# A change to a kernel

A Trainium2 kernel in raw Bass. Each change is traced through the code before it is run; then its result is given, and at the end why.

## The inputs

From the reference program:

~~~python
D_MODEL = 1024
BATCH = 1
SEQ = 512
DEPTH = 2
GRID_W = 64
CTX_LEN = 256
N_MIXERS = 2
N_ATTN_LAYERS = (DEPTH + N_MIXERS - 1) // N_MIXERS
N_RET_LAYERS = DEPTH // N_MIXERS
HEAD_DIM = 64
N_HEADS = D_MODEL // HEAD_DIM
N_KV_HEADS = N_HEADS // 4
GQA_GROUP = N_HEADS // N_KV_HEADS
WINDOW = 128
ATTN_BLOCK = 128
ATTN_PROJ = (N_HEADS + 2 * N_KV_HEADS) * HEAD_DIM
RET_HEADS = D_MODEL // 256
RET_QK_DIM = D_MODEL // RET_HEADS
RET_V_DIM = 2 * D_MODEL // RET_HEADS
RET_VWIDTH = 2 * D_MODEL
RET_CHUNK = 128
RET_PROJ = 2 * D_MODEL + 2 * RET_VWIDTH
D_FF = -(-8 * D_MODEL // (3 * 256)) * 256
ROPE_BASE = 10000.0
EPS = 1e-6
NEG_INF = -1e30
N_GROUPS = 4
GROUP_W = D_MODEL // N_GROUPS
HEADS = 4
HEAD_DIM_2 = GROUP_W // HEADS
CHUNK = 128
DIFF_QK = HEAD_DIM_2 // 2
ROT_HALF = DIFF_QK // 2
ROPE_THETA = 10000.0
Q_BLOCK = 128
D_FF_2 = 2816
G_AU, G_AV, G_BX, G_BB, G_BC, G_CF, G_DQ, G_DK, G_DV = range(9)
IN_COLS = 9 * GROUP_W
KV_COL0 = G_DK * GROUP_W
def setup_inputs(seed=0):
    out = dict(first_inputs(seed))
    for name, value in second_inputs(seed + 1).items():
        if name != "x":
            out[name + "_2"] = value
    return out
def setup_inputs(seed=0):
    import zlib
    import numpy as np
    out = dict(_drawn_inputs(seed))
    spreads = {}
    factors = {'norm1_g': 6.986,
     'norm2_g': 5.839,
     'attn_q_norm': 8.0,
     'attn_k_norm': 8.0,
     'attn_sink': 8.0,
     'ret_gn_g': 8.0,
     'norm1_g_2': 5.331,
     'norm2_g_2': 26.606,
     'gmlp_bs_2': 64.0,
     'lambda_q1_2': 41.89,
     'lambda_k1_2': 5.937,
     'lambda_q2_2': 119.643,
     'lambda_k2_2': 8.0,
     'subln_g_2': 200.0,
     'final_g_2': 23.787,
     'gmlp_ws_2': 2.704}
    for name, (base, spread) in spreads.items():
        noise = np.random.default_rng([zlib.crc32(name.encode()), seed]).standard_normal(out[name].shape)
        drawn = base * np.exp(spread * noise) if base else spread * noise
        out[name] = jnp.asarray(drawn.astype(out[name].dtype))
    for name, factor in factors.items():
        out[name] = (out[name] * factor).astype(out[name].dtype)
    return out
~~~

## The kernel

This version passes the check below. Parts that the changes do not touch are left out, as marked.

~~~python
from contextlib import ExitStack
import concourse.bass as bass
from concourse import mybir
import numpy as np
ALU = mybir.AluOpType
ACT = mybir.ActivationFunctionType
F32 = mybir.dt.float32
F32R = mybir.dt.float32r
BF16 = mybir.dt.bfloat16
AX = mybir.AxisListType.X
P = 128
D = 1024
KT = D // P
S = 512
L = 256
T = S + L
# ... lines 17 to 21 left out
NA = 6 * D // 512
A0 = 4
# ... lines 24 to 26 left out
ALL = ((0, S, 0), (S, T, 1))
# ... lines 28 to 40 left out
    def up(self, name, event, by=1):
        h = self.handle(name)
        self.n[name] += by
        self.values[name, event] = self.n[name]
        return h, by
# ... lines 46 to 48 left out
def plan_units():
    units, first = [], {}
    def add(key, tensor, indices, n):
        first[key] = len(units)
        units.extend((tensor, i, n) for i in indices)
# ... lines 54 to 67 left out
class Memory:
# ... lines 69 to 72 left out
        self.HH = t("HH", [P, KT, T], F32R)
        self.HL = t("HL", [P, KT, T], F32R)
# ... lines 75 to 89 left out
        self.PS = [ctx.enter_context(nc.psum_tensor(f"PS{b}", [P, 1024], F32)) for b in range(4)]
# ... lines 91 to 124 left out
        self.RI = t("RI", [P, T])
    def attention(self):
        t = self.tile
# ... lines 128 to 133 stand in the diff
        self.aRI = t("aRI", [P, T])
        self.aT2 = t("aT2", [P, S])
        self.aKF = t("aKF", [P, T])
        self.aCOS = t("aCOS", [P, S])
        self.aSIN = t("aSIN", [P, S])
        self.aBD = t("aBD", [P, P])
# ... lines 140 to 146 stand in the diff
        self.aMK = t("aMK", [P, 5 * P])
        self.aSK = t("aSK", [P, 16])
        self.aNM = t("aNM", [P, 16])
# ... lines 150 to 199 left out
def bank(ps, m):
    return ps[m // 2][:, 512 * (m % 2):512 * (m % 2) + 512]
def flat(t, a, b):
# ... lines 203 to 208 stand in the diff
    if b > 3:
        return [0, 1]
    return [1 + b] * (b > 0) + [2 + b, 0, 1] + [3 + b] * (b < 3)
def runs(tiles):
    out = []
    for at, k in enumerate(tiles):
        if out and out[-1][2] == 1 and k == out[-1][1] + 1:
            out[-1] = (out[-1][0], out[-1][1], 2)
        else:
            out.append((at, k, 1))
# ... lines 219 to 221 left out
def ada_slots():
    at, v = {}, 0
    for ch in range(CH):
        for j in range(FC):
            at["up", ch, j] = (v, v + 1)
            v += 2
        if ch == 0:
            for m in range(NV - 2 * FT):
                at["down", ch, m] = (v,)
                v += 1
    return at
def tensor_program(PE, M, on, FIRST):
    PS, HH, HL, WH, WL = M.PS, M.HH, M.HL, M.WH, M.WL
    def product(u, dst, src, nk, segs, after=None, ready=None):
        PE.wait_ge(*on("w_lo", u))
        if after:
            PE.wait_ge(*on(*after))
        hi, lo = src
        for k in range(nk):
            if ready:
                PE.wait_ge(*on(ready[0], (*ready[1:], k)))
            for i, (w, h) in enumerate(((WH, hi), (WH, lo), (WL, hi))):
                for a, b, _ in segs:
                    mm = PE.matmul(dst[:, a:b], w[u % 2][:, k * P:(k + 1) * P], h[:, k, a:b],
                                   start=(k == 0 and i == 0), stop=(k == nk - 1 and i == 2))
        mm.then_inc(*on.up("product", u))
    def product_pair(u, dst, segs, ready):
        for v in range(2):
            PE.wait_ge(*on("w_lo", u + v))
        for k in range(KT):
            PE.wait_ge(*on(ready[0], (*ready[1:], k)))
            for v in range(2):
                for i, (w, h) in enumerate(((WH, HH), (WH, HL), (WL, HH))):
                    for a, b, _ in segs:
                        mm = PE.matmul(dst[v][:, a:b], w[(u + v) % 2][:, k * P:(k + 1) * P], h[:, k, a:b],
# ... lines 257 to 263 stand in the diff
            if ready and m == tiles[0]:
# ... lines 265 to 271 stand in the diff
            PE.wait_ge(*on(f"ada_load{half}", (l, nb)))
            if half == 0 and before is not None:
                PE.wait_ge(*on("ada_copied", before))
            for q in range(4):
                mm = PE.matmul(M.acc[32 * q:32 * q + 32, :], M.CAC[:, l // 2, 4 * half + q, :], buf[half][:, q, :],
                               start=(half == 0), stop=(half == 1))
            mm.then_inc(*on.up("ada_sum", (l, nb, half)))
    def ada_turn(l, nb, ev):
# ... lines 280 to 283 left out
        mm.then_inc(*on.up("ada_turned", (l, nb)))
    def before_part(l, nb):
        return (l, nb - 1) if nb else (l - 1, NA - 1) if l else None
    def mean_square(tag, segs, summed):
        if summed:
            for i, t in enumerate((M.WK[2], M.WK[1])):
# ... lines 290 to 308 left out
    def feed_forward(l):
        segs = segments(l)
        gate = "gate_taken" if l < 2 else "gate_taken_conv"
        for ch in range(CH):
            up, down = FIRST["up", l, ch], FIRST["down", l, ch]
            for j in range(FC):
# ... lines 315 to 324 left out
                product(up + 2 * j, PS[0], (HH, HL), KT, segs, free[0])
                product(up + 2 * j + 1, PS[1], (HH, HL), KT, segs, free[1])
            for m in range(KT):
                after = (None, ("up_taken", (l, (ch + 1) * FC - 1)), (gate, (l, (ch + 1) * FC - 1)))[m] if m < 3 else \
                    ("x_down", (l, ch, m - 2))
                product(down + m, PS[m % 2 if m else 2], (M.DH, M.DL), FC, segs, after, ("d_lo", l, ch) if m == 0 else None)
# ... lines 331 to 356 stand in the diff
                b, n = i // 16, i % 16
                kh, ps = M.aK[:, 2 * (n // 8) + n % 2, :, :], PS[n % 2]
                if n == 0:
# ... lines 360 to 362 left out
                for at, k, count in runs(keys(b)):
                    for f in range(2):
                        mm = PE.matmul(ps[:, at * P:(at + count) * P], M.aQS[b % 2][:, n, :], kh[:, f, k * P:(k + count) * P],
                                       start=f == 0, stop=f == 1)
                mm.then_inc(*on.up("a_scores", i))
            i = step - LAG
            if 0 <= i < HEADS:
# ... lines 370 to 375 stand in the diff
                    mm = PE.transpose(PS[2][:, k * P:(k + 1) * P], M.aP[i % 4][:, k * P:(k + 1) * P], M.aID[:, :])
                mm.then_inc(*on.up("a_transposed", i))
            i = step - LAG - 2
            if i >= 0 and i % 2 == 0:
# ... lines 380 to 385 stand in the diff
                for k, kt in enumerate(tiles):
                    for g in range(2):
                        v0 = (2 * (t // 4) + g) * 64
                        mm = PE.matmul(out[64 * g:64 * g + 64, :], M.aV[:, kt, v0:v0 + 64], M.aPT[(i + g) % 4][:, k * P:(k + 1) * P],
                                       start=(k == 0), stop=(k == len(tiles) - 1))
                mm.then_inc(*on.up("a_values", i // 2))
    def retention():
        vb = [bank(PS, m) for m in range(6)]
        for h in range(4):
# ... lines 395 to 398 left out
            else:
                product(u, PS[0], (HH, HL), KT, IMG, after)
                product(u + 1, PS[1], (HH, HL), KT, IMG)
            product(u + 2, PS[2], (HH, HL), KT, ALL)
            product(u + 3, PS[3], (HH, HL), KT, ALL)
            for e in range(2):
                product(u + 4 + e, PS[e][:, 512:1024], (HH, HL), KT, IMG)
# ... lines 406 to 439 left out
            PE.wait_ge(*on("rms", ("r", h)))
            PE.wait_ge(*on("r_gate", (h, 3)))
            for n in range(4):
                half = n % 2
# ... lines 444 to 455 left out
    def mixers(l):
# ... lines 457 to 468 left out
        PE.wait_ge(*on("table", f"mixers{l}"))
# ... lines 470 to 509 left out
        for b in range(3 if n > S else 2):
            nm, k0 = (6, 0) if b < 2 else (2, S)
# ... lines 512 to 546 left out
        last = 2 if n > S else 1
        for t in range(2):
            PE.wait_ge(*on("o_squared", (l, t)))
            PE.wait_ge(*on("d_out", (l, last, 1)))
            PE.wait_ge(*on("d_turned", (l, last, 7)))
# ... lines 552 to 574 left out
def scalar_program(AC, M, on, FIRST, UNITS):
    PS, X, HH, MOD = M.PS, M.X, M.HH, M.MOD
    COPY, SQUARE, IDENT, EXP = ACT.Copy, ACT.Square, ACT.Identity, ACT.Exp
    def refill(u):
        if u >= len(UNITS):
            return
        n = UNITS[u][2]
        AC.wait_ge(*on(f"load{u % 2}", u))
        if u > 1:
            AC.wait_ge(*on("product", u - 2))
        AC.activation(M.WH[u % 2][:, 0:n], M.WR[u % 2][:, 0:n], COPY).then_inc(*on.up("w_hi", u))
    def ada_copy(l, nb, ev):
        AC.wait_ge(*on("ada_sum", (l, nb, 1)))
        if nb:
            AC.wait_ge(*on("ada_turned", (l, nb - 1)))
        AC.activation(ev, M.acc, COPY).then_inc(*on.up("ada_copied", (l, nb)))
    def rsqrt(tag, dst, var, tmp, ready):
        AC.wait_ge(*on(*ready))
        AC.activation(dst, var, ACT.Abs_reciprocal_sqrt, bias=M.EPSC[:, 0:1]).then_inc(*on.up("rsqrt", tag))
        AC.wait_ge(*on("rsqrt", tag))
        AC.activation(tmp, dst, SQUARE, scale=0.5 ** 0.5).then_inc(*on.up("rsqrt_half", tag))
# ... lines 596 to 627 left out
    def feed_forward(l, ada, tag):
# ... lines 629 to 631 left out
        if ada is not None:
            AC.wait_ge(*on("cb_load", ada))
            AC.activation(M.CB[:, :, :], M.CB[:, :, :], ACT.Silu).then_inc(*on.up("cb", ada))
        for ch in range(CH):
            up, down = FIRST["up", l, ch], FIRST["down", l, ch]
            for j in range(FC):
# ... lines 638 to 644 left out
                else:
                    AC.activation(SG[:, 0:n], PS[0][:, 0:n], COPY, scale=M.CW[:, l - 2, jj, 1:2]).then_inc(*on.up("conv_mid", (l, jj)))
# ... lines 647 to 650 left out
                AC.activation(M.DH[:, j, 0:n], HF[:, 0:n], COPY).then_inc(*on.up("d_hi", (l, jj)))
            for m in range(KT):
                refill(down + m + 2)
                if ch == CH - 1 and tag:
                    AC.wait_ge(*on("x_down", (l, ch, m)))
                    if tag == "2a" and m == 0:
                        AC.wait_ge(*on("x_load", 1))
                    if m > 1:
                        AC.wait_ge(*on("square_summed", (tag, m - 2)))
# ... lines 660 to 679 stand in the diff
            AC.activation(dst, raw[:, S:T], COPY).then_inc(*on.up("rope_ctx", n))
            if n < 8:
                continue
            AC.wait_ge(*on("rope", n))
            AC.wait_ge(*on("rope_ctx", n))
            for g in range(2):
                own, other = slice(64 * g, 64 * g + 64), slice(64 - 64 * g, 128 - 64 * g)
                kg = M.aK[:, 2 * half + g, :, :]
# ... lines 688 to 709 stand in the diff
                w = len(keys(b)) * P
                AC.wait_ge(*on("a_max", i))
                AC.wait_ge(*on("a_sink", i))
# ... lines 713 to 716 left out
            i = step - LAG - 3
            if i >= 0 and i % 2 == 0:
                b, t = i // 16, i % 16 // 2
                if t % 4 == 3:
# ... lines 721 to 733 stand in the diff
            u = FIRST["ret"] + 16 * h
            for i in range(4):
                refill(u + 2 + i)
            AC.wait_ge(*on("product", u + 3))
            for a in range(2):
                AC.activation(M.rK[:, a, S:T], PS[2 + a][:, S:T], COPY).then_inc(*on.up("rK_ctx", (h, a)))
# ... lines 740 to 751 left out
            for m in (0, 2, 4):
                AC.activation(M.rV[:, m, :], vb[m], COPY).then_inc(*on.up("rV", (h, m)))
            for e in range(4):
                d = PS[2 - e // 2][:, 512 * (e % 2):512 * (e % 2) + 512]
                AC.wait_ge(*on("r_values", (h, e)))
                AC.activation(M.rO[:, e, :], d, COPY).then_inc(*on.up("r_copied", (h, e)))
# ... lines 758 to 767 left out
            for e in range(4):
                AC.wait_ge(*on("y", (h, e)))
                AC.activation(M.rYH[:, e, :], M.rO[:, e, :], COPY).then_inc(*on.up("y_hi", (h, e)))
# ... lines 771 to 778 left out
    def mixers(l):
# ... lines 780 to 786 left out
        for m in range(nt):
            AC.activation(M.AV[:, m, :], bank(PS, m)[:, 0:L], ACT.Gelu_apprx_tanh).then_inc(*on.up("av_gelu", (l, m)))
        AC.wait_ge(*on("lambda_dots", l))
        AC.activation(M.LAM[:, 0:2], M.LAM[:, 0:2], EXP).then_inc(*on.up("lambda_exp", l))
        for i in range(12):
            refill(u + 4 + i)
            AC.wait_ge(*on("product", u + 2 + i))
            AC.activation(Z[:, i, 0:n], PS[i % 2][:, 0:n], COPY).then_inc(*on.up("z_copied", (l, i)))
        refill(u + 16)
        AC.wait_ge(*on("product", u + 14))
        AC.activation(M.DK[:, 0, :], PS[0][:, 0:T], COPY).then_inc(*on.up("z_copied", (l, 12)))
# ... lines 798 to 800 left out
        for q, t in enumerate((T1, T2)):
            mm = nt // 2
            AC.activation(t[:, 0:mm * L], flat(M.AV, q * mm, (q + 1) * mm), SQUARE).then_inc(*on.up("av_squared", (l, q)))
# ... lines 804 to 806 left out
        AC.activation(M.DK[:, 1, :], PS[1][:, 0:T], COPY).then_inc(*on.up("z_copied", (l, 13)))
        for v in range(2):
            refill(u + 18 + v)
            AC.wait_ge(*on("conv_product", (l, v)))
            AC.activation(T2[:, 0:n], T1[:, 0:n], COPY, scale=M.SW[:, v, 1:2]).then_inc(*on.up("sconv_mid", (l, v)))
        AC.wait_ge(*on("product", u + 17))
        for m in range(6):
            AC.activation(M.DV[:, m, :], bank(PS, m)[:, 0:L], COPY).then_inc(*on.up("dv_copied", (l, m)))
        def features(ms):
            for i, m in enumerate(ms):
                AC.wait_ge(*on("dft_features", (l, m)))
                AC.activation(M.Y[:, i, :, :], PS[i % 2][:, :].rearrange("p (t d) -> p t d", t=2)[:, :, 0:2 * P],
                              COPY).then_inc(*on.up("dft_copied", (l, m)))
        features(range(4))
        AC.wait_ge(*on("sconv", (l, 1)))
        for t, zt in ((0, 0), (1, 1), (2, 4), (3, 5)):
            AC.activation(HH[:, t, 0:n], Z[:, zt, 0:n], COPY).then_inc(*on.up("mix_hi", (l, t)))
        for t in range(2):
            AC.wait_ge(*on("dft_tokens", (l, 0, t)))
            AC.activation(HH[:, 4 + t, 0:S], PS[2 + t][:, 0:S], COPY).then_inc(*on.up("mix_hi", (l, 4 + t, 0) if n > S else (l, 4 + t)))
        if n > S:
            features((4, 5))
            for t in range(2):
                AC.wait_ge(*on("dft_tokens", (l, S, t)))
                AC.activation(HH[:, 4 + t, S:T], PS[2 + t][:, S:T], COPY).then_inc(*on.up("mix_hi", (l, 4 + t)))
        for b in range(3 if n > S else 2):
            nm = 6 if b < 2 else 2
            w = nm * P
            for step in range(8 + 3):
# ... lines 836 to 846 left out
                if 0 <= i < 8:
# ... lines 848 to 850 left out
                    AC.activation(M.dPT[i % 2][:, 0:nm, :], PS[2][:, 0:w].rearrange("p (a b) -> p a b", b=P),
                                  COPY).then_inc(*on.up("d_turned", (l, b, i)))
                i = step - 3
                if 0 <= i < 8 and i % 4 == 3:
# ... lines 855 to 857 left out
                    AC.activation(M.OD[:, :, a:a + P], PS[3][:, 512 * q:512 * q + 2 * P].rearrange("p (t q) -> p t q", t=2),
                                  COPY).then_inc(*on.up("d_out", (l, b, q)))
        last = 2 if n > S else 1
        N = [*M.dP[0], M.dP[1][0]]
        AC.wait_ge(*on("d_out", (l, last, 1)))
        for t in range(2):
            AC.activation(N[t][:, 0:n], M.OD[:, t, 0:n], SQUARE).then_inc(*on.up("o_squared", (l, t)))
        for t in range(2):
            rsqrt(("o", l, t), N[2 + t][:, 0:n], PS[2 + t][:, 0:n], N[t][:, 0:n], ("o_square_sum", (l, t)))
            AC.wait_ge(*on("o_scaled", (l, t)))
            AC.activation(HH[:, 6 + t, 0:n], M.OD[:, t, 0:n], COPY).then_inc(*on.up("mix_hi", (l, 6 + t)))
# ... lines 869 to 872 left out
    AC.activation(M.LT[0], M.LT[1], EXP, scale=-1.0).then_inc(*on.up("decay_exp", 0))
# ... lines 874 to 877 left out
    AC.wait_ge(*on("ada_turned", (0, A0 - 1)))
# ... lines 879 to 900 left out
def vector_program(VE, M, on, FIRST, UNITS):
    PS, X, HH, HL, MOD, SCL = M.PS, M.X, M.HH, M.HL, M.MOD, M.SCL
    def refill(u):
        if u >= len(UNITS):
            return
        n = UNITS[u][2]
        VE.wait_ge(*on("w_hi", u))
        VE.tensor_tensor(M.WL[u % 2][:, 0:n], M.WR[u % 2][:, 0:n], M.WH[u % 2][:, 0:n].bitcast(F32),
                         ALU.subtract).then_inc(*on.up("w_lo", u))
# ... lines 910 to 912 left out
    def ada_finish(l, part, v0, v1):
        VE.wait_ge(*on("ada_turned", (l, v1 // 4 - 1)))
# ... lines 915 to 920 left out
        for which in range(2):
# ... lines 922 to 942 left out
    def newton(tag, dst, var, tmp):
        VE.wait_ge(*on("rsqrt_half", tag))
        step(VE.scalar_tensor_tensor(tmp, var, EPS, tmp, ALU.add, ALU.mult), ("newton", tag))
        VE.scalar_tensor_tensor(dst, tmp, 1.5, dst, ALU.subtract, ALU.mult, reverse0=True).then_inc(*on.up("rms", tag))
        VE.wait_ge(*on("rms", tag))
# ... lines 948 to 983 left out
    def feed_forward(l, ada):
# ... lines 985 to 988 left out
        if ada is not None:
            VE.wait_ge(*on("cb", ada))
        for ch in range(CH):
            up, down = FIRST["up", l, ch], FIRST["down", l, ch]
            for j in range(FC):
# ... lines 994 to 1005 left out
                    ada_tiles(ada, slots["up", ch, j][:1])
# ... lines 1007 to 1015 left out
                if ada is not None:
                    ada_tiles(ada, slots["up", ch, j][1:])
            for m in range(KT):
# ... lines 1019 to 1024 left out
                if ada is not None:
                    ada_tiles(ada, slots.get(("down", ch, m), ()))
                if ada is not None and ch == CH - 1 and m == 0:
                    ada_bias(ada)
    def attention():
# ... lines 1030 to 1038 stand in the diff
            VE.wait_ge(*on("q_normed", n))
# ... lines 1040 to 1047 stand in the diff
            VE.tensor_tensor(dst, T1, M.aT2[:, :], ALU.add).then_inc(*on.up("rope", n))
            if n == 7:
                ada_finish(0, 2, 4 * A0, NV)
            if n < 8:
                continue
            VE.wait_ge(*on("rope", n))
            for g in range(2):
                own, other = slice(64 * g, 64 * g + 64), slice(64 - 64 * g, 128 - 64 * g)
                kg = M.aK[:, 2 * half + g, :, :]
                for i, (a, b) in enumerate(((0, L), (L, T))):
                    hi = kg[own, 0, a:b].bitcast(F32)
# ... lines 1059 to 1084 stand in the diff
                w = len(keys(b)) * P
                VE.wait_ge(*on("a_scores", i))
                m0 = P if b == 0 or b > 3 else 0
                if i > 3:
                    VE.wait_ge(*on("a_transposed", i - 4))
                VE.tensor_tensor_reduce(M.aP[i % 4][:, 0:w], PS[n % 2][:, 0:w], M.aMK[:, m0:m0 + w], -0.125,
                                        M.aSK[:, n:n + 1], ALU.add, ALU.min, M.aNM[:, n:n + 1]).then_inc(*on.up("a_max", i))
            i = at - 1
            if 0 <= i < HEADS:
                b, n = i // 16, i % 16
                w = len(keys(b)) * P
                VE.wait_ge(*on("a_exp", i))
                step(VE.reciprocal(M.aRSM[:, n:n + 1], M.aRSM[:, n:n + 1]), ("a_sum", i))
                VE.tensor_scalar(M.aP[i % 4][:, 0:w], M.aP[i % 4][:, 0:w], M.aRSM[:, n:n + 1], None,
# ... lines 1099 to 1105 stand in the diff
                    o = slice(t - 3, t + 1)
                    VE.wait_ge(*on("o_hi", (b, t // 4)))
                    VE.tensor_tensor(HL[:, o, b * P:(b + 1) * P], bank(PS, 6 + t // 4).rearrange("p (a b) -> p a b", b=P),
                                     HH[:, o, b * P:(b + 1) * P].bitcast(F32), ALU.subtract).then_inc(*on.up("o_lo", (b, t // 4)))
    def retention():
        vb = [bank(PS, m) for m in range(6)]
        T1, T2, DC, TMP, DS = M.rAT[:, 0, :], M.rAT[:, 1, :], M.rDC[:, :], M.rTMP, M.rDS
        VE.wait_ge(*on("table", "retention"))
        VE.memset(M.rON[:, :], 1.0 / 512).then_inc(*on.up("step", "rON"))
        def rope(h, what, pa, pb, dst):
# ... lines 1116 to 1118 left out
            step(VE.tensor_tensor(dst[:, 0, 0:S], T1, T2, ALU.subtract), ("r3", e))
            step(VE.tensor_tensor(T1, pa[:, 0:S], M.rSIN[:, :], ALU.mult), ("r4", e))
            step(VE.tensor_tensor(T2, pb[:, 0:S], M.rCOS[:, :], ALU.mult), ("r5", e))
            VE.tensor_tensor(dst[:, 1, 0:S], T1, T2, ALU.add).then_inc(*on.up("r_rope", e))
        for h in range(4):
# ... lines 1124 to 1177 left out
            for n in range(4):
                half = n % 2
# ... lines 1180 to 1186 left out
    def mixers(l):
# ... lines 1188 to 1194 left out
        VE.wait_ge(*on("table", f"mixers{l}"))
# ... lines 1196 to 1199 left out
        VE.tensor_scalar(LAM[:, 2:3], LAM[:, 2:3], lam0, -1.0, ALU.add, ALU.mult).then_inc(*on.up("step", ("lambda", l, 2)))
        VE.tensor_scalar(M.SLG[:, :], M.SLG[:, :], 1.0 - lam0, None, ALU.mult).then_inc(*on.up("step", ("subln", l)))
# ... lines 1202 to 1247 left out
        def low(k, a, b, src, event):
            VE.wait_ge(*on("mix_hi", event))
            VE.tensor_tensor(HL[:, k, a:b], src, HH[:, k, a:b].bitcast(F32), ALU.subtract).then_inc(*on.up("mix_lo", event))
# ... lines 1251 to 1323 left out
    for l in (2, 3):
# ... lines 1325 to 1328 left out
        if l == 2:
            norm("3a", 3, 0, ALL)
# ... lines 1331 to 1334 left out
def pool_program(PO, M, on, dram):
    X, WK = M.X, M.WK
    def squares(tag, n):
        PO.memset(WK[2][:, 0:n], 0.0).then_inc(*on.up("square_summed", (tag, -1)))
        for k in range(KT - 1):
            PO.wait_ge(*on("squared", (tag, k)))
            PO.wait_ge(*on("square_summed", (tag, k - 1)))
            PO.tensor_tensor(WK[2][:, 0:n], WK[2][:, 0:n], WK[k % 2][:, 0:n], ALU.add).then_inc(*on.up("square_summed", (tag, k)))
    def modulation(l):
        PO.dma_start(flat(M.CB, 0, 2), dram["cb"][min(l // 2, 1)]).then_inc(*on.up("cb_load", l, 16))
        for v in range(NV):
            if v > 2:
                PO.wait_ge(*on("ada_taken", (l, v - 3)))
# ... lines 1348 to 1356 stand in the diff
            if i > 3:
                PO.wait_ge(*on("a_transposed", i - 4))
            PO.tensor_copy(M.aP[i % 4][:, w:w + 1], M.aSK[:, n:n + 1]).then_inc(*on.up("a_sink", i))
    def retention():
        for h in range(4):
            for e in range(4):
                PO.wait_ge(*on("r_squared", (h, e)))
                PO.wait_ge(*on("r_gate", (h, e)))
                PO.tensor_tensor(M.rO[:, e, :], M.rO[:, e, :], M.rG[:, e, :], ALU.mult).then_inc(*on.up("r_gated", (h, e)))
    def mixers(l):
        RT = M.mRT
        PO.wait_ge(*on("table", f"mixers{l}"))
        for t in range(4):
            q = M.Z[:, 10 + t, 0:S] if t < 2 else M.DK[:, t - 2, 0:S]
            PO.wait_ge(*on("rope_swapped", (l, t)))
            PO.tensor_tensor(q, q, M.mCOS[:, :], ALU.mult)
            PO.tensor_tensor(RT[:, :], RT[:, :], M.mSIN[:, :], ALU.mult).then_inc(*on.up("rope_sin", (l, t)))
            PO.wait_ge(*on("rope_sin", (l, t)))
            PO.tensor_tensor(q, q, RT[:, :], ALU.add).then_inc(*on.up("roped", (l, t)))
    attention()
    PO.wait_ge(*on("o_lo", (5, 1)))
    squares("0b", T)
    modulation(1)
    PO.wait_ge(*on("d_lo", (0, 1, FC - 1)))
    squares("1a", T)
    retention()
    PO.wait_ge(*on("r_decayed", (3, 5)))
    squares("1b", S)
    modulation(2)
    PO.wait_ge(*on("d_lo", (1, 1, FC - 1)))
    squares("2a", T)
    for l in (2, 3):
        segs = segments(l)
        mixers(l)
        PO.wait_ge(*on("mix_lo", (l, 7)))
# ... lines 1392 to 1394 left out
        PO.wait_ge(*on("d_lo", (l, 1, FC - 1)))
        squares("3a" if l == 2 else "final", segs[-1][1])
def sync_program(SP, M, on, FIRST, UNITS, dram, out):
    def load(u):
# ... lines 1399 to 1401 left out
        if u > 1:
            SP.wait_ge(*on("w_lo", u - 2))
        SP.dma_start(M.WR[u % 2][:, 0:n], dram[tensor][i]).then_inc(*on.up(f"load{u % 2}", u, 16))
    def ada(l, nb, half, buf, after=None):
        if after is not None:
            SP.wait_ge(*on("ada_sum", (*after, half)))
        SP.dma_start(buf[half], dram["ada"][(nb + l * NA) * 2 + half]).then_inc(*on.up(f"ada_load{half}", (l, nb), 16))
    def table(name, loads):
        for t, src in loads:
            SP.dma_start(t, src).then_inc(*on.up("table", name, 16))
# ... lines 1412 to 1419 left out
    SP.dma_start(M.CW[:, :, :, :], dram["ffnconv"]).then_inc(*on.up("small", 0, 16))
    for t, name in ((M.CIN, "cin"), (M.ADB, "adb"), (M.GN, "gn"), (M.SEL, "sel"), (M.LG, "decay"), (M.FG, "finalg")):
        ap = t[:, :] if len(t.shape) == 2 else t[:].rearrange(
            {3: "p a b -> p (a b)", 4: "p a b c -> p (a b c)"}[len(t.shape)])
        SP.dma_start(ap, dram[name]).then_inc(*on.up("small", 0, 16))
    buf = [t[:, :, :] for t in M.AR0]
    for half in range(2):
        ada(0, 0, half, buf)
    SP.dma_start(M.X[:, :, :], dram["xt"].rearrange("p (k t) -> p k t", k=KT)).then_inc(*on.up("x_load", 0, 16))
    for nb in range(1, A0):
        for half in range(2):
            ada(0, nb, half, buf, (0, nb - 1))
    load(0)
    load(1)
    table("attention", ((M.aCOS[:, :], dram["cos64"]), (M.aSIN[:, :], dram["sin64"]), (M.aBD[:, :], dram["bd64"]),
                        (M.aQG[:, :], dram["qkgain"])))
# ... lines 1436 to 1448 stand in the diff
    SP.dma_start(M.aID[:, :], dram["ident"]).then_inc(*on.up("aID", 0, 16))
    u = FIRST["out", 0]
    for n in range(KT):
        load(u + n + 2)
    SP.wait_ge(*on("o_lo", (5, 1)))
    feed_forward(0)
    SP.wait_ge(*on("h_lo", ("1a", KT - 1)))
    SP.dma_start(M.X[:, :, S:T], dram["xc2"].rearrange("p (k t) -> p k t", k=KT)).then_inc(*on.up("x_load", 1, 16))
    table("retention", ((M.rCOS[:, :], dram["cos256"]), (M.rSIN[:, :], dram["sin256"]), (M.rGG[:, :], dram["gngain"])))
    u = FIRST["ret"]
    for h in range(4):
        if h:
            SP.wait_ge(*on("r_out", (h - 1, 3)))
        SP.dma_start(M.rDS, dram["dist"]).then_inc(*on.up("r_dist_load", h, 16))
        for n in range(16):
            load(u + 16 * h + n + 2)
    SP.wait_ge(*on("r_out", (3, 3)))
    feed_forward(1)
    for l in (2, 3):
        SP.wait_ge(*on("h_lo", (f"{l}a", KT - 1)))
        table(f"mixers{l}", ((M.dBD[:, :], dram["bd64"]), (M.SLG[:, :], dram["subln"][l - 2]), (M.LQ[:, :, :], dram["lambda"][l - 2]),
# ... lines 1470 to 1472 left out
        SP.dma_start(M.CN[:, :, :, :], dram["dft512"]).then_inc(*on.up("dft", (l, 0), 16))
# ... lines 1474 to 1476 left out
        if l == 2:
            SP.wait_ge(*on("dft_tokens", (l, 0, 1)))
            SP.dma_start(M.CN[:, :, 0, :], dram["dft256"]).then_inc(*on.up("dft", (l, 1), 16))
# ... lines 1480 to 1482 left out
        if l == 2:
            SP.wait_ge(*on("mix_lo", (l, 7)))
        feed_forward(l)
    for k in range(KT):
        SP.wait_ge(*on("final", k))
        SP.dma_start(out[k], M.X[:, k, 0:S]).then_inc(*on.up("stored", k, 16))
    SP.wait_ge(*on("stored", KT - 1))
def rotary(dim, feature):
    f = np.float32
    half = dim // 4
# ... lines 1493 to 1498 left out
def layout(x):
# ... lines 1500 to 1509 left out
    adb = np.concatenate([a["ada_b"], a["b_ada_2"]], 0)
    d["adb"] = adb.reshape(4, NV, P).transpose(2, 0, 1).reshape(P, -1)
    g = np.stack([np.concatenate([a["norm1_g"], a["norm1_g_2"]], 0), np.concatenate([a["norm2_g"], a["norm2_g_2"]], 0)], 1)
# ... lines 1513 to 1518 left out
    w = np.concatenate([a["ada_w"], a["w_ada_2"]], 0)
    d["ada"] = w[0].reshape(2, 4, P, 12, 512).transpose(3, 0, 2, 1, 4).reshape(24, P, 4, 512)
# ... lines 1521 to 1523 left out
    def units(w, kt):
        n = w.shape[1] // P
        return w.reshape(kt, P, n, P).transpose(2, 1, 0, 3).reshape(n, P, kt * P)
    w = a["attn_w_qkv"][0]
# ... lines 1528 to 1534 stand in the diff
    d["bd64"] = np.kron(np.eye(2, dtype=f), np.full((64, 64), 1 / 64, f))
    d["ident"] = np.eye(P, dtype=f)
    d["cos64"], d["sin64"] = rotary(64, np.arange(P) % 64)
    r, n = np.arange(P)[:, None], np.arange(3 * P)[None, :]
    mask = []
    for b in range(4):
        key = b * P - P + n
        mask.append(np.where((n >= r) & (n - r <= 2 * P) & (key >= 0) & (key < S), 0.0, -1e31))
    d["mask"] = np.stack(mask, 1).reshape(P, -1).astype(f)
    w, wo = a["ret_w_qkvg"][0], a["ret_w_o"][0]
    pair = np.concatenate([np.arange(64), np.arange(128, 192), np.arange(64, 128), np.arange(192, 256)])
    parts = []
    for h in range(4):
        parts.append(units(w[:, 256 * h + pair], KT))
        parts.append(units(w[:, D + 256 * h + pair], KT))
        parts.append(units(w[:, 4 * D + 512 * h:4 * D + 512 * h + 256], KT))
        parts.append(w[:, 2 * D + 512 * h:2 * D + 512 * (h + 1)].reshape(4, 2, P, 512).transpose(0, 2, 1, 3).reshape(4, P, UNIT))
        parts.append(units(w[:, 4 * D + 512 * h + 256:4 * D + 512 * (h + 1)], KT))
        u = wo[512 * h:512 * (h + 1)].reshape(4, P, 4, 2, P).transpose(2, 1, 3, 0, 4)
        parts.append(u.reshape(4, P, UNIT))
    wi = units(a["ffn_w_in"][1], KT)
# ... lines 1556 to 1594 left out
def program(shapes, nc_of):
    values = {}
    for final in (False, True):
# ... lines 1598 to 1600 left out
        units, first = plan_units()
# ... lines 1602 to 1619 left out
~~~

## The check

Each version is built for the chip and then run in the instruction-level simulator with its race detector on. The run must end, and the outputs must be finite and agree with the reference within bounds. A version can fail by a data race, a semaphore race, a deadlock, NaN or inf, wrong values, a read of memory that it has not written, or a refusal by the build. The simulator fills memory that was never written with NaN and refuses most reads of bytes that still belong to an earlier tile.

## Change 1, to the kernel above

~~~diff
--- before.py
+++ after.py
@@ -128,6 +128,7 @@
         self.aQ = t("aQ", [P, 8, T])
         self.aK = t("aK", [P, 4, 2, T], F32R)
         self.aV = t("aV", [P, 8, L])
+        QS0 = t("aQS0", [P, 16, P], F32R)
         top = self.top
         self.aRAW = [t(f"aR{i}", [P, T]) for i in range(2)]
         self.aSQ = t("aSQ", [P, T])
@@ -140,7 +141,7 @@
         self.aQG = t("aQG", [P, 2])
         self.aAR = t("aAR", [P, 4, 512])
         self.top = top
-        self.aQS = [t(f"aQS{i}", [P, 16, P], F32R) for i in range(2)]
+        self.aQS = [QS0, t("aQS1", [P, 16, P], F32R)]
         self.aP = [t(f"aP{i}", [P, NB]) for i in range(4)]
         self.aPT = [t(f"aPT{i}", [P, 5 * P]) for i in range(4)]
         self.aID = t("aID", [P, P])
@@ -203,6 +204,10 @@
     return t[:, a:b, :].rearrange("p a b -> p (a b)")
 def segments(l):
     return ALL if l in (0, 2) else IMG
+QK = (8, 9, 0, 1, 2, 3, 4, 5, 6, 7)
+V_PLACES = (0, 6, 7)
+def v_place(ps, m):
+    return bank(ps, V_PLACES[m // 2])[:, L * (m % 2):L * (m % 2) + L]
 HEADS = 6 * 16
 LAG = 3
 def keys(b):
@@ -257,7 +262,7 @@
                                        start=(k == 0 and i == 0), stop=(k == KT - 1 and i == 2))
                 if k == KT - 1:
                     mm.then_inc(*on.up("product", u + v))
-    def product_rows(u, nk, k0, width, tiles, dst, first, last, ready=None):
+    def product_rows(u, nk, k0, width, tiles, dst, first, last, ready=None, paired=None):
         PE.wait_ge(*on("w_lo", u))
         for at in range(nk * len(tiles)):
             k, m = (at // len(tiles), tiles[at % len(tiles)]) if ready else (at % nk, tiles[at // nk])
@@ -265,7 +270,10 @@
                 PE.wait_ge(*on(ready[0], (*ready[1:], k0 + k)))
             for i, (h, w) in enumerate(((HH, WH), (HH, WL), (HL, WH))):
                 mm = PE.matmul(dst(m), h[:, k0 + k, m * P:(m + 1) * P], w[u % 2][:, k * width:(k + 1) * width],
-                               start=(first and k == 0 and i == 0), stop=(last and k == nk - 1 and i == 2))
+                               start=(first and k == 0 and i == 0 and not (paired and m % 2)),
+                               stop=(last and k == nk - 1 and i == 2 and not (paired and m % 2 == 0)))
+            if paired and last and k == nk - 1 and m % 2 and m != tiles[-1]:
+                mm.then_inc(*on.up(paired, m // 2))
         mm.then_inc(*on.up("product", u))
     def ada_sum(l, nb, buf, before):
         for half in range(2):
@@ -331,26 +339,24 @@
     def attention():
         u = FIRST["qkv"]
         buf = (flat(M.aV, 0, 8).rearrange("p (a n) -> p a n", a=4), M.aAR)
-        for n in range(10):
-            half = n % 2
-            if n == 0:
+        for p, n in enumerate(QK):
+            if p == 0:
                 product_pair(u, PS, ALL, ("h_lo", "0a"))
-            if n > 1:
-                product(u + n, PS[half], (HH, HL), KT, ALL, ("q_squared", n - 2))
+            if p > 1:
+                product(u + p, PS[p % 2], (HH, HL), KT, ALL, ("q_squared", QK[p - 2]))
             if n < 8:
                 ada_sum(0, A0 + n, buf, (0, A0 + n - 1))
             PE.wait_ge(*on("q_squared", n))
-            PE.wait_ge(*on("table", "attention") if n == 0 else on("rms", ("q", n - 1)))
+            PE.wait_ge(*on("rms", ("q", QK[p - 1])) if p else on("table", "attention"))
             for a, b, _ in ALL:
                 mm = PE.matmul(PS[2][:, a:b], M.aBD[:, :], M.aSQ[:, a:b], start=True, stop=True)
             mm.then_inc(*on.up("q_square_sum", n))
             if n < 8:
                 ada_turn(0, A0 + n, M.aKF)
-        PE.wait_ge(*on("rms", ("q", 9)))
+        PE.wait_ge(*on("step", ("mod", 0, 2)))
         for half in range(2):
-            product_rows(u + 10 + half, 4, 4 * half, L, range(6), lambda m: bank(PS, m)[:, 0:L], half == 0, half == 1)
-        PE.wait_ge(*on("aV_odd", 5))
-        PE.wait_ge(*on("aV", 4))
+            product_rows(u + 10 + half, 4, 4 * half, L, range(6), lambda m: v_place(PS, m), half == 0, half == 1, None, "v_rows")
+        PE.wait_ge(*on("aV", 0))
         for step in range(HEADS + LAG + 2):
             i = step
             if i < HEADS:
@@ -370,6 +376,7 @@
                 PE.wait_ge(*on("a_prob", i))
                 if i == 0:
                     PE.wait_ge(*on("aID", 0))
+                    PE.wait_ge(*on("rms", ("q", QK[-1])))
                 if i > 0:
                     PE.wait_ge(*on("a_turned", i - 1))
                 for k in range(len(keys(i // 16))):
@@ -380,6 +387,8 @@
                 b, t = i // 16, i % 16 // 2
                 out = bank(PS, 6 + t // 4)[:, t % 4 * P:(t % 4 + 1) * P]
                 PE.wait_ge(*on("a_turned", i + 1))
+                if i == 0:
+                    PE.wait_ge(*on("aV", 2))
                 if t % 4 == 0 and b:
                     PE.wait_ge(*on("o_lo", (b - 1, t // 4)))
                 tiles = keys(b)
@@ -660,20 +669,20 @@
                     square(tag, m, ns)
     def attention():
         u = FIRST["qkv"]
-        for n in range(10):
-            half, raw = n % 2, M.aRAW[n % 2]
-            AC.wait_ge(*on("product", u + n))
-            if n:
-                AC.wait_ge(*on("rope", n - 1))
+        for p, n in enumerate(QK):
+            half, raw = p % 2, M.aRAW[p % 2]
+            AC.wait_ge(*on("product", u + p))
+            if p:
+                AC.wait_ge(*on("rope", QK[p - 1]))
             AC.activation(raw[:, :], PS[half][:, 0:T], COPY).then_inc(*on.up("q_raw", n))
             AC.activation(M.aSQ[:, :], PS[half][:, 0:T], SQUARE).then_inc(*on.up("q_squared", n))
-            refill(u + n + 2)
+            refill(u + p + 2)
             if n < 8:
+                if n == 0:
+                    AC.wait_ge(*on("k_lo", (1, 1, 1)))
                 ada_copy(0, A0 + n, M.aKF[:, 0:512])
             rsqrt(("q", n), M.aRI[:, :], PS[2][:, 0:T], M.aSQ[:, :], ("q_square_sum", n))
             AC.wait_ge(*on("q_normed", n))
-            if n == 8:
-                AC.wait_ge(*on("ada_turned", (0, NA - 1)))
             if n == 9:
                 AC.wait_ge(*on("k_lo", (0, 1, 1)))
             dst = M.aQ[:, n, S:T] if n < 8 else M.aKF[:, 0:L]
@@ -688,22 +697,29 @@
                 for i, (a, b) in enumerate(((0, L), (L, T))):
                     AC.activation(kg[own, 0, a:b], M.aKF[own, a:b], COPY).then_inc(*on.up("k_hi", (half, g, i)))
                     AC.activation(kg[other, 1, a:b], M.aKF[own, a:b], COPY).then_inc(*on.up("k_hi2", (half, g, i)))
-        for v in range(2):
-            refill(u + 12 + v)
-        AC.wait_ge(*on("product", u + 11))
-        for m in (0, 2, 4):
-            AC.activation(M.aV[:, m + 2 if m < 4 else m - 4, :], bank(PS, m)[:, 0:L], COPY).then_inc(*on.up("aV", m))
         def stack(b, g):
             own = slice(64 * g, 64 * g + 64)
             dst = M.aQS[b % 2][:].rearrange("p (t g) n -> p g t n", g=2)
             if b > 1:
                 AC.wait_ge(*on("a_scores", 16 * b - 17))
             AC.activation(dst[own, g], M.aQ[own, :, b * P:(b + 1) * P], COPY).then_inc(*on.up("q_hi", (b, g)))
-        AC.wait_ge(*on("aV_odd", 5))
-        AC.wait_ge(*on("q_t1", 9))
+        AC.wait_ge(*on("rope", QK[-1]))
         for g in range(2):
             stack(0, g)
+        for v in range(2):
+            refill(u + 12 + v)
+        for i in range(3):
+            AC.wait_ge(*(on("v_rows", i) if i < 2 else on("product", u + 11)))
+            a = (2, 4, 0)[i]
+            AC.activation(flat(M.aV, a, a + 2), bank(PS, V_PLACES[i]), COPY).then_inc(*on.up("aV", i))
         for step in range(HEADS + LAG + 4):
+            i = step - LAG
+            if 0 <= i < HEADS:
+                w = len(keys(i // 16)) * P
+                AC.wait_ge(*on("a_transposed", i))
+                if i > 3:
+                    AC.wait_ge(*on("a_values", (i - 4) // 2))
+                AC.activation(M.aPT[i % 4][:, 0:w], PS[2][:, 0:w], COPY).then_inc(*on.up("a_turned", i))
             i = step
             if i < HEADS:
                 b, n = i // 16, i % 16
@@ -721,13 +737,6 @@
                     AC.wait_ge(*on("a_values", i // 2))
                     AC.activation(HH[:, t - 3:t + 1, b * P:(b + 1) * P], bank(PS, 6 + t // 4).rearrange(
                         "p (a b) -> p a b", b=P), COPY).then_inc(*on.up("o_hi", (b, t // 4)))
-            i = step - LAG
-            if 0 <= i < HEADS:
-                w = len(keys(i // 16)) * P
-                AC.wait_ge(*on("a_transposed", i))
-                if i > 3:
-                    AC.wait_ge(*on("a_values", (i - 4) // 2))
-                AC.activation(M.aPT[i % 4][:, 0:w], PS[2][:, 0:w], COPY).then_inc(*on.up("a_turned", i))
     def retention():
         vb = [bank(PS, m) for m in range(6)]
         for h in range(4):
@@ -1030,9 +1039,9 @@
         u = FIRST["qkv"]
         VE.wait_ge(*on("table", "attention"))
         T1 = M.aSQ[:, 0:S]
-        for n in range(10):
-            half, raw, gain = n % 2, M.aRAW[n % 2], M.aQG[:, n // 8:n // 8 + 1]
-            refill(u + n + 2)
+        for p, n in enumerate(QK):
+            half, raw, gain = p % 2, M.aRAW[p % 2], M.aQG[:, n // 8:n // 8 + 1]
+            refill(u + p + 2)
             newton(("q", n), M.aRI[:, :], PS[2][:, 0:T], M.aSQ[:, :])
             VE.wait_ge(*on("q_raw", n))
             VE.scalar_tensor_tensor(raw[:, :], raw[:, :], gain, M.aRI[:, :], ALU.mult, ALU.mult).then_inc(*on.up("q_normed", n))
@@ -1040,8 +1049,6 @@
             step(VE.stream_shuffle(M.aT2[:, :], raw[:, 0:S], list(range(16, 32)) + list(range(16))), ("q_swapped", n))
             step(VE.tensor_tensor(M.aT2[:, :], M.aT2[:, :], M.aSIN[:, :], ALU.mult), ("q_sin", n))
             VE.wait_ge(*on("q_t1", n))
-            if n == 8:
-                VE.wait_ge(*on("ada_turned", (0, NA - 1)))
             if n == 9:
                 VE.wait_ge(*on("k_hi2", (0, 1, 1)))
             dst = M.aQ[:, n, 0:S] if n < 8 else M.aKF[:, L:T]
@@ -1059,26 +1066,23 @@
                     VE.wait_ge(*on("k_hi", (half, g, i)))
                     VE.tensor_tensor(kg[own, 1, a:b], M.aKF[own, a:b], hi, ALU.subtract)
                     VE.tensor_tensor(kg[other, 0, a:b], M.aKF[own, a:b], hi, ALU.subtract).then_inc(*on.up("k_lo", (half, g, i)))
-        for v in range(2):
-            refill(u + 12 + v)
-        VE.wait_ge(*on("product", u + 11))
-        for m in (1, 3, 5):
-            VE.tensor_copy(M.aV[:, m + 2 if m < 4 else m - 4, :], bank(PS, m)[:, 0:L]).then_inc(*on.up("aV_odd", m))
-        VE.wait_ge(*on("aV", 4))
-        VE.wait_ge(*on("q_t1", 9))
-        VE.memset(M.aMK[:, P:4 * P], 0.0)
-        VE.wait_ge(*on("mask", 0))
-        VE.tensor_scalar(M.aSK[:, :], M.aSK[:, :], -1.0, None, ALU.mult).then_inc(*on.up("aSK", 0))
-        VE.wait_ge(*on("aSK", 0))
         def stack(b, g):
             own, other = slice(64 * g, 64 * g + 64), slice(64 - 64 * g, 128 - 64 * g)
             dst = M.aQS[b % 2][:].rearrange("p (t g) n -> p g t n", g=2)
             VE.wait_ge(*on("q_hi", (b, g)))
             VE.tensor_tensor(dst[other, g], M.aQ[own, :, b * P:(b + 1) * P], dst[own, g].bitcast(F32),
                              ALU.subtract).then_inc(*on.up("q_stacked", (b, g)))
+        VE.wait_ge(*on("rope", QK[-1]))
         for g in range(2):
             stack(0, g)
-        for at in range(HEADS + LAG + 4):
+        for v in range(2):
+            refill(u + 12 + v)
+        VE.wait_ge(*on("rope_ctx", QK[-1]))
+        VE.memset(M.aMK[:, P:4 * P], 0.0)
+        VE.wait_ge(*on("mask", 0))
+        VE.tensor_scalar(M.aSK[:, :], M.aSK[:, :], -1.0, None, ALU.mult).then_inc(*on.up("aSK", 0))
+        VE.wait_ge(*on("aSK", 0))
+        for at in range(HEADS + LAG + 5):
             i = at
             if i < HEADS:
                 b, n = i // 16, i % 16
@@ -1099,7 +1103,7 @@
                                  ALU.mult).then_inc(*on.up("a_prob", i))
                 if n in (4, 9) and b < 5:
                     stack(b + 1, n // 9)
-            i = at - LAG - 3
+            i = at - LAG - 4
             if i >= 0 and i % 2 == 0:
                 b, t = i // 16, i % 16 // 2
                 if t % 4 == 3:
@@ -1348,9 +1352,9 @@
             PO.dma_start(M.AT[v % 3][:, :], dram["adat"][l - 1, v]).then_inc(*on.up(f"mod_load{v % 3}", (l, v), 16))
     def attention():
         PO.wait_ge(*on("table", "attention"))
-        for n in range(10):
+        for p, n in enumerate(QK):
             PO.wait_ge(*on("q_normed", n))
-            PO.tensor_tensor(M.aSQ[:, 0:S], M.aRAW[n % 2][:, 0:S], M.aCOS[:, :], ALU.mult).then_inc(*on.up("q_t1", n))
+            PO.tensor_tensor(M.aSQ[:, 0:S], M.aRAW[p % 2][:, 0:S], M.aCOS[:, :], ALU.mult).then_inc(*on.up("q_t1", n))
         PO.wait_ge(*on("aSK", 0))
         for i in range(HEADS):
             w, n = len(keys(i // 16)) * P, i % 16
@@ -1436,13 +1440,14 @@
     u = FIRST["qkv"]
     buf = (M.aV[:, :, :].rearrange("p (a b) n -> p a (b n)", b=2), M.aAR[:, :, :])
     for n in range(12):
-        if n < 8:
+        part = {0: 0}.get(n, n - 2 if 2 < n < 10 else None)
+        if part is not None:
             for half in range(2):
-                ada(0, A0 + n, half, buf, (0, A0 + n - 1))
+                ada(0, A0 + part, half, buf, (0, A0 + part - 1))
         load(u + n + 2)
-    SP.wait_ge(*on("aV_odd", 5))
-    SP.wait_ge(*on("aV", 4))
-    SP.wait_ge(*on("q_t1", 9))
+    SP.wait_ge(*on("rope", QK[-1]))
+    SP.wait_ge(*on("rope_ctx", QK[-1]))
+    SP.wait_ge(*on("ada_sum", (0, NA - 1, 1)))
     for t, src in ((M.aSK[:, :], dram["sink"]), (M.aMK[:, 0:P], dram["mask"][:, 3 * P:4 * P]),
                    (M.aMK[:, 4 * P:5 * P], dram["mask"][:, 5 * P:6 * P])):
         SP.dma_start(t, src).then_inc(*on.up("mask", 0, 16))
@@ -1528,7 +1533,7 @@
     heads = [h for p in range(2) for j in range(4) for h in ((2 * p) * 4 + j, (2 * p + 1) * 4 + j)]
     order = np.concatenate([np.arange(h * 64, h * 64 + 64) for h in heads])
     wv = w[:, 1280:].reshape(2, 4, P, L).transpose(0, 2, 1, 3).reshape(2, P, UNIT)
-    d["wqkv"] = np.concatenate([units(w[:, order], KT), units(w[:, 1024:1280], KT), wv], 0)
+    d["wqkv"] = np.concatenate([units(w[:, 1024:1280], KT), units(w[:, order], KT), wv], 0)
     d["wo0"] = units(a["attn_w_o"][0][order], KT)
     d["sink"] = np.broadcast_to(a["attn_sink"][0][heads].reshape(1, 16), (P, 16))
     d["qkgain"] = np.stack([np.tile(a["attn_q_norm"][0], 2), np.tile(a["attn_k_norm"][0], 2)], 1)
~~~

### Trace

**1. The hunks.**
- Memory: `QS0` ([P,16,P], 8192 B) moves in front of `top`; `aRAW` through `aAR` shift by 8192 B.
- `QK`, `V_PLACES`, `v_place`: K units come first; V goes to banks 0, 6 and 7, two row tiles per bank.
- `product_rows`: `paired` alters start/stop and raises `v_rows`.
- PE attention: order by `QK`, waits on `step` mod, `aV` 0, `rms` of 7 and `aV` 2.
- Scalar: a `k_lo(1,1,1)` wait, stack before V, three `aV` copies, `a_turned` moved before exp.
- Vector: the `ada_turned` wait and odd copies go, `rope_ctx` is awaited, and `o_lo` comes one trip later.
- Pool: `aRAW[p % 2]`. SP: ada parts remapped, new waits before the mask. Layout: K units first.

**2. Weights.** `QK` gives p=0→8, p=1→9, p=2→0, p=9→7. `wqkv` now holds units 0,1 = columns 1024:1280 (K), 2..9 = Q and 10,11 = V. `half = p % 2` gives 0 for n=8 and 1 for n=9, so `2 * half + g` in aK is unchanged. The gain column n//8 still follows n.

**3. V accumulation.** Without `ready`, k is inner and m outer. In half 0, m=0, k=0 starts and clears bank 0 on all four quadrants. Then m=1 writes columns 256:512 without start. Are those bits clear? m=0 set only columns 0:256, and the Trainium skill's PSUM page says a write without the flag overwrites where the bit is clear. So m=1 overwrites, then adds. m=2 starts bank 6 and m=4 bank 7. Half 1 never starts and adds everywhere. `v_rows` rises in half 1 at m=1 and m=3; m=5 is excluded and carries `product`. No matmul carries two increments.

**4. V banks against earlier users.** Bank 0 was last read by scalar at p=8 (n=6); PE awaited `q_squared(6)`, which follows `q_raw` on the scalar queue. PS[2] is not touched by V. The exact places of `M.acc` and the turned columns are left out. Whichever of banks 6 and 7 they use, `ada_turn(0,11)` follows `ada_copied`, and PE awaits `("mod",0,2)` from the vector. The body of `ada_finish` is left out, so whether that step is its last PSUM read cannot be checked.

**5. V copies.** i=0 copies m=0,1 into slots 2,3; i=1 copies m=2,3 into 4,5; i=2 copies m=4,5 into 0,1. The old map m+2 or m−4 gives the same slots. Both shapes are [P,512]. aV was the ada landing buffer; its last reader is `ada_sum(0,11)`, earlier on PE than `v_rows`, and matmuls complete in order.

**6. Scores and values.** Head 0 writes PS[0] columns 0:512 (keys [2,0,1,3]) after `aV` 0. Head 1 uses PS[1], whose readers ended by `q_squared(7)`. The first transpose into PS[2] awaits `rms` of 7, after scalar and vector read it. Values in banks 6/7 and reads of aV await `aV` 2, which counts 3. Scalar may still be reading bank 6 during head 0, a different bank.

**7. aKF.** For n=8 scalar writes 0:256 and vector 256:768. For n=9 the waits `k_lo(0,1,1)` and `k_hi2(0,1,1)` stand. At n=0 (p=2), `ada_copy` overwrites 0:512. Could vector still read it? `k_lo(1,1,1)` is awaited first, and scalar's own reads precede. The removed `ada_turned` waits guarded the reverse order, which no longer occurs. Later turns of aKF are closed by `ada_turned(nb-1)` inside `ada_copy`.

**8. SP order.** Parts: n=0→0, n=1,2 none, n=3→1, n=9→7. At n=3 SP awaits `ada_sum(0,4)`, issued by PE at p=2 after unit u+2, loaded at n=0. PE p=3 needs u+3 (n=1), p=4 needs u+4 (n=2). At n=9 SP awaits `ada_sum(0,10)` at p=8, whose unit u+8 was loaded at n=6. No cycle.

**9. Tail waits.** Scalar after rope 7: stack, refill u+12 (product u+10), refill u+13 (product u+11). PE reaches u+11 after the vector's mod step, which needs only `ada_turned(0,11)`. Vector's stack needs `q_hi`, issued by scalar before those refills. Vector's mask wait depends on SP, whose loads u+12 and u+13 precede it and need `w_lo` of u+10 and u+11, from p=8 and p=9. This also terminates.

**10. Overlay, offsets from the new top.** Phase one: aR0 0, aR1 3072, aSQ 6144, aRI 9216, aT2 12288, aKF 14336, aCOS 17408, aSIN 19456, aBD 21504, aQG 22016, aAR about 22024–30216. Phase two: aQS1 0–8192, then four aP of about 2.5 KiB (NB is left out), aPT, aID near 28.7K, aMK near 29.2K–31.8K. aID and aMK lie partly on aAR. Their DMAs await `ada_sum(0,11,1)`; the memset follows vector's `ada_turned(0,11)`. aP over aKF: pool awaits `aSK`, raised after the same vector wait. aQS1 over aRAW and aSQ: scalar awaited rope 7, itself behind `q_t1`; its own `rope_ctx` 7 read of aRAW is closed by `a_max`, which vector issues after awaiting `rope_ctx` 7. aPT over aCOS/aSIN/aBD follows rope 7 and PE order. Phase two's total is unchanged, and phase one plus 8192 is about 38.4K against roughly 40K, so the peak hardly moves. Whether the shifted tables meet a prologue buffer such as AR0 depends on left-out lines.

**11. Same-engine reads of aQ.** Scalar's context copies `rope_ctx` 0..7 feed its own stack(4) without a direct wait. Vector awaits `rope_ctx` 7 before `a_max(0)`, and scalar awaits `a_max`, so the order is carried. Vector's own stack(0) has the rope 7 wait.

**12. Reordered loop.** At scalar step s, `a_transposed(s-3)` comes first. PE step s needs `a_prob(s-3)`, made on vector trip s−2 from `a_exp(s-3)`, and `a_turned(s-4)`, scalar step s−1. `a_values((i-4)//2)` comes at PE step at most i+1, before scalar step i+3. For i=6, o_hi is at scalar step 12 (values at PE step 11), and `o_lo` on vector trip 13. The last, i=94, is trip 101 of range 104. PE's next need, t=4 of block b at step 16b+13, follows trip 16b+5.
The scores' wait for a free PS half is in left-out lines; the change leaves it alone.

**13. Weighing.** No fault follows from the printed lines. The riskiest new access is the unflagged m odd matmul sharing a bank, closed by `start=(first and k == 0 and i == 0 and not (paired and m % 2))` with m even issued first; next is writing aKF at n=0, closed by the `k_lo(1,1,1)` wait. What remains is the mod step's meaning and the shifted overlay against unseen buffers, either of which would most likely show as a race. The forecast is a pass.

Verdict before the run: it passes the check (chance of passing: 82 in 100).

### Result

The version failed with a data race.

~~~text
RaceCondition: Single-core race (core 0)
WRITE(aKF_82) without proper synchronization with prior op READ(aKF_82) which is Activation instruction #69, but this WRITE is only synchronized with Activation instructions through #68.
Prior Instruction I-18662 : ACT Activation out=[dt.float32r@aK_74_set+5632:[[6144, 64], [1, 512]]] in=[dt.float32@aKF_82_set+49408:[[768, 64], [1, 512]], 0, 1, 0] func=ActivationFunctionType.Copy  update:S[k_hi2]++1
Current Instruction I-18673 : ACT Activation wait:S[ada_turned]>=4 out=[dt.float32@aKF_82_set:[[768, 128], [1, 512]]] in=[dt.float32@PS3_set:[[1024, 128], [1, 512]], 0, 1, 0] func=ActivationFunctionType.Copy  update:S[ada_copied]++1
~~~

## Trying a fix

The message names two scalar copies. I-18662, Activation #69, reads aKF from partition 64, column 256 (49408 = 64*768 + 256), and raises k_hi2 for (1, 1, 1). I-18673 is ada_copy(0, A0), which overwrites aKF columns 0:512 and is ordered only through #68, the k_hi copy of (1, 1, 1). The added k_lo(1, 1, 1) wait covers vector's reads, but vector awaits only k_hi, which scalar issues before k_hi2. Moving K first set this off; step 7's "scalar's own reads precede" takes issue order for completion. The repair must await k_hi2(1, 1, 1) beside k_lo, before ada_copy. The n == 9 write is sound: it covers 0:256, whose last k_hi2 read precedes the k_hi counted behind k_lo(0, 1, 1), and vector's write of 256:768 awaits k_hi2(0, 1, 1).

~~~diff
--- before.py
+++ after.py
@@ -681,4 +681,5 @@
                 if n == 0:
                     AC.wait_ge(*on("k_lo", (1, 1, 1)))
+                    AC.wait_ge(*on("k_hi2", (1, 1, 1)))
                 ada_copy(0, A0 + n, M.aKF[:, 0:512])
             rsqrt(("q", n), M.aRI[:, :], PS[2][:, 0:T], M.aSQ[:, :], ("q_square_sum", n))
~~~

Waiting for k_hi2(1, 1, 1) closes scalar's last read of aKF, while k_lo still closes vector's. The awaited copy was issued earlier on the same queue and needs nothing later, so no deadlock or extra space arises. Later ada copies already follow ada_turned. What remains is whatever this early stop hid: the shared V banks, the shifted overlay and the mod step whose body is left out. A pass is likely, with some doubt for those. Chance of passing: 82 in 100.

The patched version passed the check.

The run confirms that the `k_hi2` wait closes the reported race and that no second fault stood behind it in the simulator; the patched version was not run on a chip. The patch cures the fault and keeps the whole change. It gives up only the freedom to begin `ada_copy(0, A0)` before the last `k_hi2` copy has completed. The printed lines allow another repair, which was not run: issuing each `k_hi2` copy before its `k_hi` copy would put the last reader ahead of the `k_hi` that vector awaits before `k_lo(1,1,1)`.

## Why change 1 failed

The rule behind the message: before a write over the same bytes, a same-engine read on ScalarE must be proven complete by a wait or an explicit drain, the wait leading back, directly or through another engine's semaphores, to a semaphore raised by the reader or by a later compute instruction of its engine; queue order alone does not count. In the passing kernel the ada copies for n=0 to 7 came before any K unit, so none followed these reads.

On a chip only the checker likely objects (not run). The Trainium skill's PSUM page calls the ScalarE queue strict FIFO, and its ScalarE page gives back-to-back overlap of about 93 ns. The `q_raw` and `q_squared` activations of n=0, 768 columns each and so at least 640 ns of streaming each, stand between read and write.

The trace in hindsight. Step 7 visited the exact place and closed it wrongly. Tracing `k_lo(1,1,1)` back through the one increment that vector awaits before it would have shown that the last `k_hi2` stays uncovered.

The neighbouring guard was a hint: at n=9 vector awaits `k_hi2(0,1,1)` explicitly before writing columns 256:768.

Step 13 repeated the error by naming the `k_lo(1,1,1)` wait as the closing line, and so its claim that no fault follows from the printed lines is false as well. It also ranked the shared-bank matmul as the riskiest access, which the patched version keeps unchanged. Step 11 did follow a same-engine dependence through another engine's semaphores; step 7 did not get that treatment.

To carry over. When a reorder puts a write after reads on the same engine, follow each awaited semaphore back to the last reader of the overlapping columns or to a later compute instruction of that engine. A wait that covers the instruction before that reader does not satisfy this checker.
